# A change to a kernel

A Trainium2 kernel in raw Bass for eight cores. Each change is traced through the code before it is run; then its result is given, and at the end why.

## The inputs

From the reference program:

~~~python
D_MODEL = 1024
BATCH = 8
SEQ = 2048
DEPTH = 1
DEC_BATCH = 32
DEC_SEQ = 16
PAST_LEN = 1024
D_CONV = D_MODEL // 2
D_ATTN = D_MODEL - D_CONV
N_HEADS = 8
HEAD_DIM = D_ATTN // N_HEADS
CONV_WIDTH = 31
D_FF = -(-8 * D_MODEL // (3 * 256)) * 256
IN_COLS = 2 * D_CONV + 3 * D_ATTN + N_HEADS
Q_BLOCK = 128
EPS = 1e-6
NEG_INF = -1e30
def setup_inputs(seed: int = 0) -> dict:
    key = jax.random.key(seed)
    ks = jax.random.split(key, 24)
    def nrm(k, shape, scale):
        return jax.random.normal(k, shape, jnp.float32) * scale
    L = DEPTH
    return {
        'x_prompt': nrm(ks[0], (BATCH, SEQ, D_MODEL), 1.0),
        'x_sample': nrm(ks[1], (DEC_BATCH, DEC_SEQ, D_MODEL), 1.0),
        'cache_k': nrm(ks[2], (L, DEC_BATCH, PAST_LEN, N_HEADS, HEAD_DIM), 1.0),
        'cache_v': nrm(ks[3], (L, DEC_BATCH, PAST_LEN, N_HEADS, HEAD_DIM), 1.0),
        'cache_logf': jax.nn.log_sigmoid(2.0 + nrm(ks[4], (L, DEC_BATCH, PAST_LEN, N_HEADS), 1.0)),
        'state_conv': nrm(ks[5], (L, DEC_BATCH, CONV_WIDTH - 1, D_CONV), 0.5),
        'c_prompt': nrm(ks[6], (BATCH, D_MODEL), 1.0),
        'c_sample': nrm(ks[7], (DEC_BATCH, D_MODEL), 1.0),
        'w_ada': nrm(ks[8], (L, D_MODEL, 6 * D_MODEL), D_MODEL ** -0.5),
        'b_ada': nrm(ks[9], (L, 6 * D_MODEL), 0.02),
        'norm1_g': 1.0 + nrm(ks[10], (L, D_MODEL), 0.02),
        'w_in': nrm(ks[11], (L, D_MODEL, IN_COLS), D_MODEL ** -0.5),
        'b_f': 2.0 + nrm(ks[12], (L, N_HEADS), 0.5),
        'q_norm_g': 1.0 + nrm(ks[13], (L, N_HEADS, HEAD_DIM), 0.02),
        'k_norm_g': 1.0 + nrm(ks[14], (L, N_HEADS, HEAD_DIM), 0.02),
        'conv_w': nrm(ks[15], (L, CONV_WIDTH, D_CONV), CONV_WIDTH ** -0.5),
        'conv_b': nrm(ks[16], (L, D_CONV), 0.02),
        'conv_ln_g': 1.0 + nrm(ks[17], (L, D_CONV), 0.02),
        'conv_ln_b': nrm(ks[18], (L, D_CONV), 0.02),
        'w_out': nrm(ks[19], (L, D_MODEL, D_MODEL), D_MODEL ** -0.5),
        'norm2_g': 1.0 + nrm(ks[20], (L, D_MODEL), 0.02),
        'w_gate': nrm(ks[21], (L, D_MODEL, D_FF), D_MODEL ** -0.5),
        'w_up': nrm(ks[22], (L, D_MODEL, D_FF), D_MODEL ** -0.5),
        'w_down': nrm(ks[23], (L, D_FF, D_MODEL), D_FF ** -0.5),
    }
~~~

## The kernel

This version passes the check below. Parts that the changes do not touch are left out, as marked.

~~~python
from contextlib import ExitStack
import numpy as np
import concourse.bass as bass
import concourse.mybir as mybir
from concourse.bass_utils import run_bass_kernel_spmd
F32 = mybir.dt.float32
BF16 = mybir.dt.bfloat16
AF = mybir.ActivationFunctionType
ALU = mybir.AluOpType
AX = mybir.AxisListType
D = 1024
S = 2048
NT = 16
TS_ = 64
TT_ = S + TS_
DC = 512
NH = 8
HD = 64
CW = 31
DFF = 2816
NF = DFF // 128
PAST = 1024
EPS = 1e-6
IN_SPECS = dict(
# ... lines 25 to 30 left out
SMALL_A = dict(cT=(0, 40), b_adaT=(48, 48), n1gT=(96, 8), n2gT=(112, 8), bf_bc=(128, 8), ones=(144, 128))
SMALL_B = dict(gqk=(0, 1024), triU=(1024, 128), triLs=(1152, 128), triUb=(1280, 64), masks=(1344, 128),
               conv_wG=(1472, 128), conv_bT=(1600, 4), ln_gT=(1616, 4), ln_bT=(1632, 4))
SMALL_C = dict(ident=(0, 128), ones=(128, 128), maskd=(256, 128), delta=(384, 32))
OUT_SPECS = dict(
# ... lines 36 to 38 left out
class Events:
    def __init__(self, nc, stack, known):
        self.nc, self.stack, self.known = nc, stack, known
        self.sems, self.count, self.value = {}, {}, {}
    def sem(self, name):
        name = name.split(".")[0]
        if name not in self.sems:
            self.sems[name] = self.stack.enter_context(self.nc.semaphore(name))
        return self.sems[name]
    def sig(self, name, *key, by=1):
        s = name.split(".")[0]
        self.count[s] = self.count.get(s, 0) + by
        self.value[(name,) + key] = self.value["last", name] = self.count[s]
        return self.sem(name), by
    def at(self, name, *key):
        if not key and self.known:
            return self.sem(name), self.known["last", name]
        return self.sem(name), self.known[(name,) + key] if self.known else 1
def build_program():
    return emit(emit({})[1])[0]
def emit(known):
    nc = bass.Bass("TRN2", target_bir_lowering=False)
    I = {k: nc.dram_tensor(k, list(v), F32, kind="ExternalInput").ap() for k, v in IN_SPECS.items()}
    O = {k: nc.dram_tensor(k, list(v), F32, kind="ExternalOutput").ap() for k, v in OUT_SPECS.items()}
    x1s = nc.dram_tensor("x1_scratch", [16, 128, 8, 128], F32, kind="Internal").ap()
    x1ss = nc.dram_tensor("x1_scratch_s", [128, 8, 64], F32, kind="Internal").ap()
# ... lines 65 to 67 left out
    ARENA = 212736
    arena = st.enter_context(nc.sbuf_tensor("arena", [128, ARENA // 4], F32))
    ps = [st.enter_context(nc.psum_tensor(f"ps{i}", [128, 1024], F32)) for i in range(4)]
    def bank(b, n=512):
        return ps[b // 2][:, 512 * (b % 2):512 * (b % 2) + n]
    def bankb(b):
        return bank(b).bitcast(BF16)
    class Zone:
        def __init__(self, lo, hi):
            self.at, self.hi = lo, hi
# ... lines 78 to 94 left out
    gqk, triU, triLs, triUb, masks, conv_wG, conv_bT, ln_gT, ln_bT = (small_b[:, o:o + n] for o, n in SMALL_B.values())
    identb, onesb, maskd, delta = (small_c[:, o:o + n] for o, n in SMALL_C.values())
    cT = cT.rearrange("p (a b) -> p a b", a=8)
    sgc, siluT = z((8, 5), F32), z((8, 8), BF16)
# ... lines 99 to 133 left out
    ZB = z.at
# ... lines 135 to 140 left out
    z = Zone(62976, 119296)
    conv_w = z((4, 4, 8, 32), BF16)
    urep = [z((4, 544), BF16) for _ in range(5)]
    z.at = 94720
# ... lines 145 to 148 left out
    PT = [z((1024,), BF16) for _ in range(3)]
# ... lines 150 to 168 left out
    SIL = z.at
# ... lines 170 to 185 left out
    def rows(i):
        return 128 if i < 16 else 64
    def xbuf(t):
        if t < 4:
            return xpre[:, t]
        return xring[(t - 4) % 3] if t < 16 else xring[0].rearrange("p a b -> p (a b)")[:, 0:512].rearrange(
            "p (a b) -> p a b", a=8)
    def bc_tok(m):
        return m[:, :, 1:5].unsqueeze(3).to_broadcast([128, 8, 4, 16])
    def by_stream(ap):
        return ap.rearrange("p k (b t) -> p k b t", b=4)
    SQ_AT, SUM_AT, FIN_AT = (0, 2, 4, 5), (1, 3, 4, 5), (2, 4, 5, 6)
    W_ORDER = (0, 1, 2, 4, 3, 5, 6, 7)
# ... lines 199 to 206 left out
    NB = len(att)
    def pair(n):
        return 2 if n < 4 else 2 * (n % 2)
    def width(n):
        return sum(512 - 128 * f for c, f, o in att[n][2])
    RATE = [1, 1, 1, 1, 4]
    C0 = [6, 38, 70, 102, 139]
    def conv_end(j, c):
        return C0[j] + (8 * (c + 1) - 1) // RATE[j]
# ... lines 216 to 219 left out
    ST = {conv_end(j, 3) + 2: j for j in range(5)}
    LN_R = {conv_end(j, 3) + 5: j for j in range(5)}
    LN_C = {conv_end(j, 3) + 6 + c: (j, c) for j in range(5) for c in range(4)}
    CAT = {block_end[j, 2 * a + 1] + 2: (j, a) for j in range(4) for a in range(4)}
    UNIT = {18 + 15 * w: w for w in range(8)}
    MODS = {9 + 8 * g: 8 + g for g in range(16)}
    LAST = NB + 4
    def sum_bank(t):
        return 6 + t % 2 if t < 4 else (4, 5, 7, 7)[t % 4]
    def bank_of(*event):
        return known.get(("bank",) + event, 0)
    def sync_program(e):
        def load_x(t):
            if t >= 7:
                e.wait_ge(*at("h_lo", t - 3))
                e.wait_ge(*at("h_hi", t - 3))
            e.dma_start(out=xbuf(t), in_=I["xt"][t] if t < 16 else I["xst"]).then_inc(
                *sig(f"xp{t}" if t < 4 else f"x{(t - 4) % 3}", t, by=16))
# ... lines 238 to 245 left out
        def store_kv(i):
            R = rows(i)
            e.wait_ge(*at("kn", i))
            e.dma_start(out=O["kp"][128 * i:128 * i + 128, :] if i < 16 else O["ksm"], in_=kout[0:R]).then_inc(
                *sig("k_out", i, by=16))
            e.wait_ge(*at("vout", i))
            e.dma_start(out=O["vp"][128 * i:128 * i + 128, :] if i < 16 else O["vsm"], in_=vout[0:R]).then_inc(
                *sig("v_out", i, by=16))
# ... lines 254 to 309 left out
        def load_x1(j):
            if j == 4:
                e.dma_start(out=x1rS, in_=x1ss).then_inc(*sig("x1r2", by=16))
                return
            if j >= 2:
                e.wait_ge(*at("y", j - 2, 7))
            for t in range(4):
                e.dma_start(out=x1r[j % 2][:, t], in_=x1s[4 * j + t]).then_inc(*sig(f"x1r{j % 2}", j, by=16))
# ... lines 318 to 332 left out
    def gpsimd_program(e):
# ... lines 334 to 337 left out
        def tree(t, sq, sq_event, end):
            R = rows(t)
            v = sq if t < 16 else sq.rearrange("p a b -> p (a b)")[:, 0:512].rearrange("p (a b) -> p a b", a=8)
            e.wait_ge(*at(sq_event, t))
            e.tensor_tensor(out=v[:, 0:4], in0=v[:, 0:4], in1=v[:, 4:8], op=ALU.add).then_inc(*sig("pool.t4" + end, t))
            e.wait_ge(*at("pool.t4" + end, t))
            e.tensor_tensor(out=v[:, 0:2], in0=v[:, 0:2], in1=v[:, 2:4], op=ALU.add).then_inc(*sig("pool.t2" + end, t))
            e.wait_ge(*at("pool.t2" + end, t))
            e.tensor_tensor(out=v[:, 0], in0=v[:, 0], in1=v[:, 1], op=ALU.add).then_inc(*sig("pool.tree" + end, t))
# ... lines 347 to 363 left out
        def head_gain(i):
            R = rows(i)
            def gain(qk):
                e.wait_ge(*at("qk_act.rstd", i, qk))
                if i > 0:
                    e.wait_ge(*at(("qn", "kn")[qk], i - 1))
                elif qk == 1:
                    e.wait_ge(*at("pool.gq"))
                e.tensor_tensor(out=Gqk[0:R, 512 * qk:512 * qk + 512].rearrange("p (h d) -> p h d", h=NH),
                                in0=gqk[0:R, 512 * qk:512 * qk + 512].rearrange("p (h d) -> p h d", h=NH),
                                in1=nst[0:R, 2, 8 * qk:8 * qk + 8].unsqueeze(2).to_broadcast([R, NH, HD]),
                                op=ALU.mult).then_inc(*sig("pool.G", i, qk))
            gain(1)
# ... lines 377 to 403 left out
        def tap_weights(c):
            e.tensor_tensor(out=conv_w[:, c].rearrange("p g s m -> p (g s) m"),
                            in0=delta.unsqueeze(1).to_broadcast([128, 32, 32]),
                            in1=conv_wG[:, 32 * c:32 * c + 32].unsqueeze(2).to_broadcast([128, 32, 32]),
                            op=ALU.mult).then_inc(*sig("tap_w", c))
        def load_wa(g):
            if g > 8:
                e.wait_ge(*at("mod_mm", g - 1))
            e.dma_start(out=wa1, in_=I["w_ada"][g]).then_inc(*sig("wa_next", g, by=16))
        def load_cache(w):
            if w > 0:
                e.wait_ge(*at("s_sc", w - 1))
            e.dma_start(out=kc_, in_=I["ckT"][w // 2, w % 2]).then_inc(*sig("ck", w, by=16))
            if w > 0:
                e.wait_ge(*at("s_pv", w - 1))
            e.dma_start(out=vc_, in_=I["cvk"][w // 2, w % 2]).then_inc(*sig("cv_in", w, by=16))
# ... lines 420 to 428 left out
        for n in range(LAST):
# ... lines 430 to 439 left out
            if n - 1 in UNIT:
# ... lines 441 to 447 left out
                e.tensor_tensor(out=PTs.rearrange("p c a q -> p (c a q)").rearrange("p (m q) -> p m q", q=16), in0=Pf,
                                in1=Ecache[:, b, 4 * hf:4 * hf + 4, :].rearrange("p c h -> p (c h)").unsqueeze(2)
                                .to_broadcast([128, 32, 16]), op=ALU.mult).then_inc(*sig("PTs", w))
            if n - 4 in UNIT and UNIT[n - 4] < 7:
                load_cache(UNIT[n - 4] + 1)
# ... lines 453 to 466 left out
        def load_gu(g):
            if g >= 2:
                e.wait_ge(*at("up", 2 * (g - 2) + 1, 4))
            e.dma_start(out=wgu[g % 2], in_=I["w_gu"][g]).then_inc(*sig(f"wgu{g % 2}", g, by=16))
# ... lines 471 to 481 left out
    def scalar_program(e):
# ... lines 483 to 491 left out
        def square(t):
            e.wait_ge(*at(f"xp{t}" if t < 4 else f"x{(t - 4) % 3}", t))
            if t > 0:
                e.wait_ge(*at("ns", t - 1))
            sq = sqx if t < 16 else sqx.rearrange("p a b -> p (a b)")[:, 0:512].rearrange("p (a b) -> p a b", a=8)
            e.activation(out=sq, in_=xbuf(t), func=AF.Square).then_inc(*sig("xsq", t))
        def root(t, r, b, tag):
            R = rows(t)
            e.wait_ge(*at("ns" + tag, t))
            if t >= 2:
                e.wait_ge(*at("xr" + tag, t - 2))
            e.activation(out=r[:, 0:R], in_=bank(b)[:, 0:R], func=AF.Ln, scale=1.0 / D, bias=eps_t).then_inc(
                *sig("rstd_act.ln" + tag, t))
            e.wait_ge(*at("rstd_act.ln" + tag, t))
            e.activation(out=r[:, 0:R], in_=r[:, 0:R], func=AF.Exp, scale=-0.5).then_inc(*sig("rstd_act.r" + tag, t))
        def modulate_lo(t, src, dst, gA, gB, tag):
            if t == 16:
                return
            e.wait_ge(*at("xr" + tag, t))
            for k in range(4):
                e.activation(out=dst[:, k], in_=src[:, k], func=AF.Identity, scale=gA[:, k, 0:1],
                             bias=gB[:, k, 0:1]).then_inc(*sig("h_lo" + tag, t))
# ... lines 514 to 521 left out
        def glu(j, c):
            n = chunks[j][1]
            b = 2 * (c % 2) + 1
            e.wait_ge(*at("u_ps", j, c))
            if j + c > 0:
                e.wait_ge(*at("u", j - (c == 0), (c - 1) % 4))
            e.activation(out=sgt[:, 0:n], in_=bank(b)[:, 0:n], func=AF.Exp, scale=-1.0).then_inc(*sig("glu_act.exp", j, c))
            e.wait_ge(*at("glu_act.exp", j, c))
            e.activation(out=sgt[:, 0:n], in_=sgt[:, 0:n], func=AF.Ln, bias=one_t).then_inc(*sig("glu_act.ln", j, c))
            e.wait_ge(*at("glu_act.ln", j, c))
            e.activation(out=sgt[:, 0:n], in_=sgt[:, 0:n], func=AF.Exp, scale=-1.0).then_inc(*sig("glu_act.sig", j, c))
        def heads_q(i):
            e.wait_ge(*at("qk_t", i))
            e.copy(out=qT[0:70, :, 128 * i:128 * i + 128],
                   in_=bankb(5)[0:70].rearrange("p (h t) -> p h t", h=NH)).then_inc(*sig("qT", i))
        def head_square(i, qk):
            R = rows(i)
            e.wait_ge(*at(("q_ps", "k_ps")[qk], i))
            if i > 0:
                e.wait_ge(*at("qk_dve.ss", i - 1, qk))
            e.activation(out=sqk[0:R, 512 * qk:512 * qk + 512], in_=bank(2 * (i % 2) + qk)[0:R], func=AF.Square).then_inc(
                *sig("qk_act.sq", i, qk))
        def head_root(i, qk):
            R = rows(i)
            h8 = slice(8 * qk, 8 * qk + 8)
            e.wait_ge(*at("qk_dve.ss", i, qk))
            if i > 0:
                e.wait_ge(*at("pool.G", i - 1, qk))
            e.activation(out=nst[0:R, 1, h8], in_=nst[0:R, 0, h8], func=AF.Ln, scale=1.0 / HD, bias=eps_t[0:R]).then_inc(
                *sig("qk_act.ln", i, qk))
            e.wait_ge(*at("qk_act.ln", i, qk))
            e.activation(out=nst[0:R, 2, h8], in_=nst[0:R, 1, h8], func=AF.Exp, scale=-0.5).then_inc(
                *sig("qk_act.rstd", i, qk))
        for j in range(5):
            nxt = tiles_of[j + 1] if j < 4 else []
            for s in range(8):
                if s == 0:
                    R = rows(4 * j)
# ... lines 560 to 577 left out
                elif s - 4 < len(tiles_of[j]):
                    i = tiles_of[j][s - 4]
                    R = rows(i)
# ... lines 581 to 657 left out
    def vector_program(e):
# ... lines 659 to 661 left out
        def mod_add(g, b):
            e.wait_ge(*at("mod_mm", g))
            for cc in range(2):
                e.tensor_scalar(out=mod[:, g // 4, (g % 4) * 2 + cc, :], in0=bank(b)[:, cc * 8:cc * 8 + 5],
                                scalar1=b_adaT[:, g * 2 + cc:g * 2 + cc + 1], scalar2=None, op0=ALU.add).then_inc(
                    *sig("mod", g))
        def scale_rows(A, k, gT, name):
            e.scalar_tensor_tensor(out=A, in0=mod[:, k], scalar=1.0, in1=gT.unsqueeze(2).to_broadcast([128, 8, 5]),
                                   op0=ALU.add, op1=ALU.mult).then_inc(*sig(name))
        def times_root(t, src, dst, r, tag):
            R = rows(t)
            e.wait_ge(*at("rstd_act.r" + tag, t))
            if tag and t > 0:
                e.wait_ge(*at("h_hi2", t - 1))
                e.wait_ge(*at("h_lo2", t - 1))
            e.tensor_tensor(out=dst, in0=src, in1=r[:, 0:R].unsqueeze(1).to_broadcast([128, 8, R]), op=ALU.mult).then_inc(
                *sig("xr" + tag, t))
        def modulate_hi(t, src, dst, gA, gB, tag):
            e.wait_ge(*at("xr" + tag, t))
            if t < 16:
                for k in range(4, 8):
                    e.tensor_scalar(out=dst[:, k], in0=src[:, k], scalar1=gA[:, k, 0:1], scalar2=gB[:, k, 0:1],
                                    op0=ALU.mult, op1=ALU.add).then_inc(*sig("h_hi" + tag, t))
            else:
                e.tensor_tensor(out=by_stream(src), in0=by_stream(src), in1=bc_tok(gA), op=ALU.mult).then_inc(
                    *sig("h_hi.s" + tag))
                e.wait_ge(*at("h_hi.s" + tag))
                e.tensor_tensor(out=by_stream(dst), in0=by_stream(src), in1=bc_tok(gB), op=ALU.add).then_inc(
                    *sig("h_hi" + tag, t))
# ... lines 691 to 711 left out
        def heads_k(i):
            e.wait_ge(*at("qk_t", i))
            e.tensor_copy(out=kT[0:70, :, 128 * i:128 * i + 128],
                          in_=bankb(6)[0:70].rearrange("p (h t) -> p h t", h=NH)).then_inc(*sig("kT", i))
        for j in range(5):
# ... lines 717 to 719 left out
            R = rows(4 * j)
            for s in range(8):
                if s == 0:
# ... lines 723 to 725 left out
                    e.tensor_tensor(out=zt[0:R, 0:m], in0=bank(7)[0:R, 0:8 * m].rearrange("p (i h) -> p i h", h=NH),
                                    in1=bf_bc[0:R].unsqueeze(1).to_broadcast([R, m, NH]), op=ALU.add).then_inc(
                        *sig("lf_dve.z", j))
                if s == 0:
# ... lines 730 to 807 left out
        def sample_heads():
            e.wait_ge(*at("qk_t", 16))
            e.wait_ge(*at("qz0"))
            pq = bankb(7)[0:64, 0:512].rearrange("p (a two b q) -> p a two b q", a=4, two=2, b=4)
            pk = bankb(7)[0:64, 512:1024].rearrange("p (a two t) -> p a two t", a=4, two=2)
            for par in range(2):
                for a in range(4):
                    e.tensor_copy(out=qz[64 * par:64 * par + 64, a, :, par, :], in_=pq[:, a, par]).then_inc(
                        *sig("qk_s", par))
                e.tensor_copy(out=kTs[64 * par:64 * par + 64], in_=pk[:, :, par]).then_inc(*sig("qk_s", par))
        blk = 0
        for n in range(LAST):
# ... lines 820 to 868 left out
            if n < NB and block_end[att[n][0], att[n][1]] == n:
# ... lines 870 to 878 left out
                e.tensor_tensor(out=catT[(blk // 2) % 2][:, :, 64 * (h % 2):64 * (h % 2) + 64], in0=po[:, :, 0:64],
                                in1=rec.unsqueeze(2).to_broadcast([128, 4, 64]), op=ALU.mult).then_inc(*sig("o_n", blk))
                blk += 1
            if n in CAT:
# ... lines 883 to 906 left out
            if n == 15:
                e.wait_ge(*at("s_act.snew"))
                for par in range(2):
                    e.tensor_tensor(out=en32[0:64, :, :, par, :], in0=en32[0:64, :, :, par, :],
                                    in1=Enew[0:64].rearrange("p (a two) -> p a two", two=2)[:, :, par].unsqueeze(2)
                                    .unsqueeze(3).to_broadcast([64, 4, 4, 16]), op=ALU.mult).then_inc(*sig("s_dve.E"))
                e.wait_ge(*at("s_dve.E"))
                e.tensor_tensor(out=PTn[0:64].rearrange("p a b c d -> p a (b c d)"),
                                in0=en32[0:64].rearrange("p a b c d -> p a (b c d)"),
                                in1=masks[0:64].unsqueeze(1).to_broadcast([64, 4, 128]), op=ALU.mult).then_inc(
                    *sig("s_dve.P"))
            if n in LN_R:
                j = LN_R[n]
                n_ = chunks[j][1]
                e.wait_ge(*at("ysq", j, 3))
                for c in range(4):
                    e.tensor_tensor(out=yf[:, c, 0:n_], in0=yf[:, c, 0:n_], in1=mean_t[:, 0:n_],
                                    op=ALU.subtract).then_inc(*sig("ln_dve.sub", j, c))
                e.wait_ge(*at("ln_act.rstd", j))
                for c in range(4):
                    e.wait_ge(*at("ln_dve.sub", j, c))
                    e.tensor_tensor(out=yf[:, c, 0:n_], in0=yf[:, c, 0:n_], in1=rstd_t[:, 0:n_],
                                    op=ALU.mult).then_inc(*sig("ln_dve.norm", j, c))
        def norm2(t):
            src = x1[:, t] if t < 16 else x1S
            dst = xr2 if t < 16 else xr2.rearrange("p a b -> p (a b)")[:, 0:512].rearrange("p (a b) -> p a b", a=8)
            times_root(t, src, dst, rstd2[t % 2], "2")
            modulate_hi(t, dst, h2T[:, :, 128 * t:128 * t + rows(t)], A2, B2, "2")
        e.wait_ge(*at("mod", 23))
        for j in range(4):
            e.wait_ge(*at(f"x1_in{j}"))
            for blk in range(8):
                e.wait_ge(*at("mix", j, blk))
                xv = x1[:, 4 * j:4 * j + 4, blk, :]
                e.scalar_tensor_tensor(out=xv, in0=bank(bank_of("mix", j, blk)).rearrange("p (i t) -> p i t", i=4),
                                       scalar=G1[:, blk, 0:1], in1=xv, op0=ALU.mult, op1=ALU.add).then_inc(
                    *sig("x1", j, blk))
                if j > 0 and blk >= 4:
                    norm2(4 * (j - 1) + blk - 4)
        e.wait_ge(*at("mix", 4, 7))
        e.wait_ge(*at("x1_in4"))
        e.wait_ge(*at("h_hi2", 11))
        e.wait_ge(*at("h_lo2", 11))
        mS = xr2.rearrange("p a b -> p (a b)")[:, 0:512].rearrange("p (a b) -> p a b", a=8)
        e.tensor_tensor(out=by_stream(mS), in0=by_stream(bank(bank_of("mix", 4, 7)).rearrange("p (k t) -> p k t", k=8)),
                        in1=bc_tok(G1), op=ALU.mult).then_inc(*sig("x1S"))
        e.wait_ge(*at("x1S"))
        e.tensor_tensor(out=x1S, in0=mS, in1=x1S, op=ALU.add).then_inc(*sig("x1", 4, 0))
        e.wait_ge(*at("x1", 4, 0))
        for t in range(12, 17):
            norm2(t)
        k = 0
        for f in range(NF):
            for ci, (t0, n) in enumerate(chunks):
                e.wait_ge(*at("up", f, ci))
                e.wait_ge(*at("sil", f, ci))
                if f == 15 and ci == 0:
                    e.wait_ge(*at("x1_out"))
                e.tensor_tensor(out=hid[:, f, t0:t0 + n], in0=bank(bank_of("up", f, ci))[:, 0:n], in1=sil[k % 2][:, 0:n],
                                op=ALU.mult).then_inc(*sig("hid", f, ci))
                k += 1
        for j in (0, 1, 2, 4, 3):
            if j == 4:
                e.wait_ge(*at("down", 4, 7))
                e.wait_ge(*at("x1r2"))
                e.tensor_tensor(out=by_stream(yS),
                                in0=by_stream(bank(bank_of("down", 4, 7)).rearrange("p (k t) -> p k t", k=8)),
                                in1=bc_tok(G2), op=ALU.mult).then_inc(*sig("yS"))
                e.wait_ge(*at("yS"))
                e.tensor_tensor(out=yS, in0=yS, in1=x1rS, op=ALU.add).then_inc(*sig("y", 4, 0))
                continue
            e.wait_ge(*at(f"x1r{j % 2}", j))
            for blk in range(8):
                e.wait_ge(*at("down", j, blk))
                if blk >= 4 or j > 0:
                    jp = (j if blk >= 4 else j - 1, (blk - 4) % 8)
                    e.wait_ge(*at(f"y_out{blk % 4}", *jp))
                e.scalar_tensor_tensor(out=yo[blk % 4].rearrange("p (i t) -> p i t", i=4),
                                       in0=bank(bank_of("down", j, blk)).rearrange("p (i t) -> p i t", i=4),
                                       scalar=G2[:, blk, 0:1], in1=x1r[j % 2][:, :, blk, :], op0=ALU.mult,
                                       op1=ALU.add).then_inc(*sig("y", j, blk))
    def tensor_program(e):
        def mm(out, lhsT, rhs, start, stop):
            return e.matmul(out=out, lhsT=lhsT, rhs=rhs, start=start, stop=stop, skip_group_check=True)
        def modulation(g, wa, loaded, b, freed):
            if freed:
                e.wait_ge(*at(*freed))
            e.wait_ge(*at(*loaded))
            for cc in range(2):
                for kc in range(8):
                    m = mm(bank(b)[:, cc * 8:cc * 8 + 8], wa[:, kc, cc * 128:(cc + 1) * 128], siluT[:, kc, :], kc == 0,
                           kc == 7)
            m.then_inc(*sig("mod_mm", g))
        def norm_sum(t, sq, b, tag, *freed):
            R = rows(t)
            e.wait_ge(*at("pool.tree" + tag, t))
            if freed:
                e.wait_ge(*at(*freed))
            v = sq[:, 0, 0:R] if t < 16 else sq.rearrange("p a b -> p (a b)")[:, 0:64]
            mm(bank(b)[:, 0:R], ones, v, True, True).then_inc(*sig("ns" + tag, t))
        e.wait_ge(*at("consts"))
        e.wait_ge(*at("siluT"))
        for g in range(8):
            modulation(W_ORDER[g], wa8[W_ORDER[g]], ("wa_cast", g), 4 + g % 2, ("mod", W_ORDER[g - 2]) if g >= 2 else None)
            if g < 4:
                norm_sum(g, sqx, sum_bank(g), "", *(("rstd_act.ln", g - 2) if g >= 2 else ()))
        def channels(j, c):
            t0, n = chunks[j]
            if j == 0:
                e.wait_ge(*at(f"w_u{c}"))
            if c >= 2:
                e.wait_ge(*at("u", j, c - 2))
            elif j > 0:
                e.wait_ge(*at("qn", 4 * (j - 1) + c + 2))
            for ag in range(2):
                for kc in range(8):
                    m = mm(bank(2 * (c % 2) + ag)[:, 0:n], w_u[:, c, kc, 128 * ag:128 * ag + 128], hT[j % 2][:, kc, 0:n],
                           kc == 0, kc == 7)
            m.then_inc(*sig("u_ps", j, c))
        def qkv(j, c):
            i = 4 * j + c
            R = rows(i)
            hv = hT[j % 2][:, :, 128 * c:128 * c + R]
            if j == 0 and c == 0:
                e.wait_ge(*at("w_qk"))
                e.wait_ge(*at("w_vf"))
                e.wait_ge(*at("mod", 7))
            e.wait_ge(*(at("qn", i - 2) if c >= 2 else at("u", j, c + 2)))
            for qk in (1, 0):
                for kc in range(8):
                    m = mm(bank(2 * (i % 2) + qk)[0:R], hv[:, kc], w_qk[:, kc, 512 * qk:512 * qk + 512], kc == 0, kc == 7)
                m.then_inc(*sig(("q_ps", "k_ps")[qk], i))
            if c == 0 and j < 4:
                e.wait_ge(*at("rstd_act.ln", 4 * j + 4))
            elif i > 0:
                e.wait_ge(*at("vout", i - 1))
            for kc in range(8):
                m = mm(bank(4)[0:R], hv[:, kc], w_vf[:, kc, 0:512], kc == 0, kc == 7)
            m.then_inc(*sig("v_ps", i))
        def heads(i):
            e.wait_ge(*at("qn", i))
            e.wait_ge(*at("pool.Ks", i))
            if i > 0:
                e.wait_ge(*at("qT", i - 1))
                e.wait_ge(*at("kT", i - 1))
            else:
                e.wait_ge(*at("consts_b"))
            if i % 4 == 0 and i < 12:
                e.wait_ge(*at("rstd_act.ln", i + 5))
            for src, b in ((Qs, 5), (Ks, 6)):
                for h in range(NH):
                    m = e.transpose(out=bankb(b)[0:70, 128 * h:128 * h + 128], in_=src[i % 2][:, h, :], identity=identb)
            m.then_inc(*sig("qk_t", i))
        def forget(j):
            e.wait_ge(*at("h_hi", tiles_of[j][-1]))
            if j < 4:
                e.wait_ge(*at("h_lo", tiles_of[j][-1]))
            if j == 0:
                e.wait_ge(*at("w_vf"))
            if j < 4:
                e.wait_ge(*at("rstd_act.ln", 4 * j + 3))
            else:
                e.wait_ge(*at("aug_dve.cum", 3))
            for c, i in enumerate(tiles_of[j]):
                R = rows(i)
                for kc in range(8):
                    m = mm(bank(7)[0:R, 8 * c:8 * c + 8], hT[j % 2][:, kc, 128 * c:128 * c + R], w_vf[:, kc, 512:520],
                           kc == 0, kc == 7)
            m.then_inc(*sig("f_ps", j))
        for j in range(5):
            nxt = tiles_of[j + 1] if j < 4 else []
            forget(j)
            for s in range(8):
                if s < 4:
                    channels(j, s)
                    if s == 0 and j > 0:
                        heads(4 * j - 1)
                    if s == 2 and j < 4:
                        if j == 0:
                            e.wait_ge(*at("consts_2"))
                        e.wait_ge(*at("spre", 4 * j + 3))
                        e.wait_ge(*at("lf_dve.z", j))
                        mm(bank(7)[:, 32:64], triU, logf[:, 4 * j:4 * j + 4].rearrange("p i h -> p (i h)"), True, False)
                        mm(bank(7)[:, 32:64], ones, spre[:, 4 * j:4 * j + 4].rearrange("p i h -> p (i h)"), False,
                           True).then_inc(*sig("cum_ps", j))
                elif s - 4 < len(tiles_of[j]):
                    qkv(j, s - 4)
                    if s > 4:
                        heads(4 * j + s - 5)
                for c, t in enumerate(nxt):
                    if SUM_AT[c] == s:
                        norm_sum(t, sqx, sum_bank(t), "", *(("mod", 7) if j == 0 and c < 2 else ("vout", t - 5) if c == 0
                                                            else ("qT", t - 6) if c == 1 else ("aug_dve.cum", j) if c == 2
                                                            else ("rstd_act.ln", t - 1)))
        def scores(n):
            j, h, parts = att[n]
            b = pair(n)
            if n >= 6:
                e.wait_ge(*at("pt", n - 2))
            elif n == 0:
                e.wait_ge(*at("u", 4, 3))
                e.wait_ge(*at("qT", 15))
                e.wait_ge(*at("kT", 15))
            elif n == 4:
                e.wait_ge(*at("qn", 16))
            else:
                e.wait_ge(*at("pt", 3 if n == 5 else n - 1))
            for c, f, o in parts:
                q0 = 512 * j + 128 * f
                w = 512 - 128 * f
                diagonal = c >= 4 * j
                m = mm(bank(b, 1024)[:, o:o + w], kT[0:70, h, 128 * c:128 * c + 128], qT[0:70, h, q0:q0 + w], True,
                       not diagonal)
                if diagonal:
                    m = mm(bank(b, 1024)[:, o:o + 128], identb, maskd, False, True)
            m.then_inc(*sig("sc", n))
        def values(n, blk):
            j, h, parts = att[n]
            first = n == 0 or att[n - 1][0:2] != (j, h)
            po = bank(5 - blk % 2)
            if first:
                if blk >= 2:
                    e.wait_ge(*at("o_n", blk - 2))
                elif blk == 0:
                    e.wait_ge(*at("pool.V", 15))
                else:
                    e.wait_ge(*at("vout", 16))
            e.wait_ge(*at("pt", n))
            for c, f, o in parts:
                for q in range(f, 4):
                    m = mm(po[:, 65 * q:65 * q + 65], PT[n % 3][:, o + 128 * (q - f):o + 128 * (q - f) + 128],
                           Vaug[:, c, h, :], first, c == 4 * j + q)
                    first = False
            m.then_inc(*sig("pv", n))
        def taps(n, late):
            for j in range(5):
                s0 = (n - C0[j]) * RATE[j]
                if not 0 <= s0 < 32:
                    continue
                t0, w = chunks[j]
                for s in range(s0, min(s0 + RATE[j], 32)):
                    c, step = s // 8, s % 8
                    if (c > s0 // 8) != late:
                        continue
                    k = 4 * j + c
                    if step == 0:
                        if j == 0:
                            e.wait_ge(*at("tap_w", c))
                        if k > 0:
                            e.wait_ge(*at("yf", (k - 1) // 4, (k - 1) % 4))
                        e.wait_ge(*at(f"urep{k % 5}", j, c))
                    for g in range(4):
                        p = slice(32 * g, 32 * g + 32)
                        if j < 4:
                            m = mm(bank(6)[p], conv_w[:, c, g, step], urep[k % 5][:, g, 4 * step:4 * step + 512],
                                   step == 0, step == 7)
                        else:
                            u = urep[k % 5][:, g, 0:176].rearrange("p (b t) -> p b t", b=4)
                            m = mm(bank(6)[p, 0:64].rearrange("p (b t) -> p b t", b=4), conv_w[:, c, g, step],
                                   u[:, :, 4 * step:4 * step + 16], step == 0, step == 7)
                    if step == 7:
                        m.then_inc(*sig("cv", j, c))
        last = None
        blk = 0
        scores(0)
        for n in range(LAST):
            if n + 1 < NB:
                scores(n + 1)
            taps(n, False)
            if n == 2:
                e.wait_ge(*at("lf_dve.z", 4))
                e.wait_ge(*at("qn", 16))
                e.wait_ge(*at("pool.Ks", 16))
                for src, o in ((Qs, 0), (Ks, 512)):
                    for h in range(NH):
                        m = e.transpose(out=bankb(7)[0:64, o + 64 * h:o + 64 * h + 64], in_=src[0][0:64, h, 0:64],
                                        identity=identb[0:64, 0:64])
                m.then_inc(*sig("qk_t", 16))
                last = ("qk_s", 1)
            if n == 8:
                e.wait_ge(*at(*last))
                e.wait_ge(*at("s_pool.post", 0))
                mm(bank(7)[:, 0:256], triLs, clf.rearrange("p b c h -> p (b c h)"), True, False)
                mm(bank(7)[:, 0:256], ones, spost.rearrange("p b c h -> p (b c h)"), False, True)
                mm(bank(7)[0:64, 256:264], triUb[0:64], logf[0:64, 16], True, True).then_inc(*sig("s_pe.cache"))
                last = ("s_act.new",)
            if n == 13:
                e.wait_ge(*at(*last))
                for a in range(4):
                    m = mm(bank(7)[0:64, 128 * a:128 * a + 128], kTs[:, a], qz[:, a].rearrange("p b c d -> p (b c d)"),
                           True, True)
                m.then_inc(*sig("s_pe.snew"))
                last = ("s_act.snew",)
            if n in UNIT:
                w = UNIT[n]
                e.wait_ge(*at(*last))
                e.wait_ge(*at("ck", w))
                for c in range(4):
                    for a in range(4):
                        m = mm(bank(7)[:, 128 * c + 32 * a:128 * c + 32 * a + 32], kc_[:, a, 128 * c:128 * c + 128],
                               qz[:, a, w // 2].rearrange("p c d -> p (c d)"), True, True)
                m.then_inc(*sig("s_sc", w))
                last = ("s_act.P", w)
            if n in MODS:
                modulation(MODS[n], wa1, ("wa_next", MODS[n]), 7, last)
                last = ("mod", MODS[n])
            if n in ST:
                j = ST[n]
                w = chunks[j][1]
                e.wait_ge(*at(*last))
                e.wait_ge(*at("ybf", j, 3))
                for c in range(4):
                    m = mm(bank(7)[:, 0:w], onesb, ybf[:, c, 0:w], c == 0, c == 3)
                m.then_inc(*sig("st1", j))
                last = ("ln_dve.mean", j)
            if n - 1 in ST:
                j = ST[n - 1]
                w = chunks[j][1]
                e.wait_ge(*at(*last))
                e.wait_ge(*at("ysq", j, 3))
                for c in range(4):
                    m = mm(bank(7)[:, 0:w], onesb, ysq[:, c, 0:w], c == 0, c == 3)
                m.then_inc(*sig("st2", j))
                last = ("ln_dve.var", j)
            if n < NB:
                values(n, blk)
                if block_end[att[n][0], att[n][1]] == n:
                    blk += 1
            taps(n, True)
            if n in CAT:
                j, a = CAT[n]
                e.wait_ge(*at(*last))
                e.wait_ge(*at("o_n", 8 * j + 2 * a + 1))
                for q in range(4):
                    m = e.transpose(out=bankb(7)[:, 128 * q:128 * q + 128], in_=catT[(4 * j + a) % 2][:, q], identity=identb)
                m.then_inc(*sig("tr_cat", j, a))
                last = ("cat_a", j, a)
            if n - 4 in UNIT:
                w = UNIT[n - 4]
                b, hf = w // 2, w % 2
                e.wait_ge(*at(*last))
                e.wait_ge(*at("PTs", w))
                e.wait_ge(*at("cv_in", w))
                if w == 1:
                    e.wait_ge(*at("s_dve.P"))
                    e.wait_ge(*at("pool.V", 16))
                for a in range(4):
                    for c in range(4):
                        m = mm(bank(7)[:, 32 * a:32 * a + 32], vc_[:, c, 128 * a:128 * a + 128], PTs[:, c, a], c == 0,
                               hf == 0 and c == 3)
                    if hf == 1:
                        m = mm(bank(7)[:, 32 * a:32 * a + 32], Vnew[0:64, 128 * a:128 * a + 128],
                               PTn[0:64, a, b].rearrange("p c d -> p (c d)"), False, True)
                for c in range(4):
                    m = mm(bank(7)[:, 128:256], onesb, PTs[:, c].rearrange("p a q -> p (a q)"), c == 0, hf == 0 and c == 3)
                if hf == 1:
                    m = mm(bank(7)[:, 128:256].rearrange("p (a q) -> p a q", a=4), onesb[0:64],
                           PTn[0:64, :, b].rearrange("p a c d -> p a (c d)"), False, True)
                m.then_inc(*sig("s_pv", w))
                last = ("s_acc", w)
        ring, ring_free = [0], [("pt", NB - 1), ("pt", NB - 1), ("pt", NB - 1), ("pt", NB - 1), ("o_n", 31), ("o_n", 31)]
        def next_bank(freed_by, name, *key):
            b = ring[0] % 6
            ring[0] += 1
            e.wait_ge(*at(*ring_free[b]))
            ring_free[b] = freed_by
            ev.value[("bank", name) + key] = b
            return b
        def sum2(t):
            R = rows(t)
            e.wait_ge(*at("xsq2", t))
            if t >= 2:
                e.wait_ge(*at("rstd_act.ln2", t - 2))
            for k in range(8):
                v = sq2[t % 2][:, k] if t < 16 else sq2[0].rearrange("p a b -> p (a b)")[:, 64 * k:64 * k + 64]
                m = mm(bank(6 + t % 2)[:, 0:R], ones, v, k == 0, k == 7)
            m.then_inc(*sig("ns2", t))
        e.wait_ge(*at("w_o"))
        e.wait_ge(*at("cat_a", 3, 3))
        e.wait_ge(*at("cat_c", 4, 3))
        e.wait_ge(*at("s_dve.cat"))
        for j, (t0, n) in enumerate(chunks):
            b = next_bank(("x1", 4, 0), "mix", 4, 7) if j == 4 else None
            for blk in range(8):
                if j < 4:
                    b = next_bank(("x1", j, blk), "mix", j, blk)
                o = bank(b)[:, 0:512] if j < 4 else bank(b)[:, 64 * blk:64 * blk + 64]
                for kc in range(8):
                    cat = catC[:, kc, t0:t0 + n] if kc < 4 else qT[:, 2 * (kc - 4), t0:t0 + n] if j < 4 else catAs[:, kc - 4]
                    m = mm(o, w_o[:, kc, 128 * blk:128 * blk + 128], cat, kc == 0, kc == 7)
                if j < 4 or blk == 7:
                    m.then_inc(*sig("mix", j, blk))
                if 0 < j < 4 and blk >= 3 and blk < 7:
                    sum2(4 * (j - 1) + blk - 3)
        for f in range(NF):
            g, fo = f // 2, f % 2
            if fo == 0:
                e.wait_ge(*at(f"wgu{g % 2}", g))
            for ci, (t0, n) in enumerate(chunks):
                if f == 0:
                    e.wait_ge(*at("h_hi2", min(4 * ci + 3, 16)))
                    if ci < 4:
                        e.wait_ge(*at("h_lo2", 4 * ci + 3))
                for gu, name, freed_by in ((0, "gate", "sil"), (1, "up", "hid")):
                    b = next_bank((freed_by, f, ci), name, f, ci)
                    for kc in range(8):
                        m = mm(bank(b)[:, 0:n], wgu[g % 2][:, gu, kc, 128 * fo:128 * fo + 128], h2T[:, kc, t0:t0 + n],
                               kc == 0, kc == 7)
                    m.then_inc(*sig(name, f, ci))
# ... lines 1316 to 1319 left out
        for j in (0, 1, 2, 4, 3):
# ... lines 1321 to 1323 left out
            for blk in range(8):
# ... lines 1325 to 1327 left out
                for f in range(NF):
                    m = mm(o, wd[:, f, 128 * blk:128 * blk + 128], hid[:, f, t0:t0 + n], f == 0, f == NF - 1)
                if j < 4 or blk == 7:
                    m.then_inc(*sig("down", j, blk))
# ... lines 1332 to 1339 left out
_CACHE = {}
def _consts():
# ... lines 1342 to 1350 left out
    c["delta"] = np.tile(np.eye(32, dtype=np.float32), (4, 1))
# ... lines 1352 to 1354 left out
def _packed(cols, parts):
    out = np.zeros((128, cols), np.float32)
    for (o, n), v in parts:
        v = np.asarray(v, np.float32)
        out[0:v.shape[0], o:o + n] = v.reshape(v.shape[0], n)
    return out
def kernel(x_prompt, x_sample, cache_k, cache_v, cache_logf, state_conv, c_prompt, c_sample,
           w_ada, b_ada, norm1_g, w_in, b_f, q_norm_g, k_norm_g, conv_w, conv_b, conv_ln_g,
           conv_ln_b, w_out, norm2_g, w_gate, w_up, w_down):
    f = lambda a: np.ascontiguousarray(np.asarray(a, dtype=np.float32))
# ... lines 1365 to 1371 left out
    def fm(v, nch):
        return f(np.asarray(v).reshape(nch, 128).T)
    def by_row(w):
        w = np.asarray(w)
        return w.reshape(w.shape[0] // 128, 128, w.shape[1]).transpose(1, 0, 2)
# ... lines 1377 to 1379 left out
    tiled = lambda v: np.tile(np.asarray(v).reshape(1, -1), (128, 1))
    sb_ = dict(cst, gqk=np.concatenate([tiled(q_norm_g[0]), tiled(k_norm_g[0])], 1),
               conv_wG=np.pad(np.asarray(conv_w[0]), ((0, 1), (0, 0))).reshape(8, 4, 16, 32).transpose(
                   1, 3, 2, 0).reshape(128, 128),
               conv_bT=fm(conv_b[0], 4), ln_gT=fm(conv_ln_g[0], 4), ln_bT=fm(conv_ln_b[0], 4))
# ... lines 1385 to 1410 left out
    R = res.results
# ... lines 1412 to 1424 left out
~~~

## The check

Each version is built for the chip and then run in the instruction-level simulator with its race detector on. The run must end, and the outputs must be finite and agree with the reference within bounds. A version can fail by a data race, a semaphore race, a deadlock, NaN or inf, wrong values, a read of memory that it has not written, or a refusal by the build. The simulator fills memory that was never written with NaN and refuses most reads of bytes that still belong to an earlier tile.

## Change 1, to the kernel above

~~~diff
--- before.py
+++ after.py
@@ -1111,6 +1111,9 @@
                 e.wait_ge(*at("qn", 16))
             else:
                 e.wait_ge(*at("pt", 3 if n == 5 else n - 1))
+            if n >= 6:
+                for _ in range(2):
+                    mm(bank(b), identb, conv_w[:, 0].rearrange("p g s m -> p (g s m)")[:, 0:512], True, True)
             for c, f, o in parts:
                 q0 = 512 * j + 128 * f
                 w = 512 - 128 * f
~~~

### Trace

1. One hunk, inside `scores(n)`. For `n >= 6` it puts two `mm(bank(b), identb, conv_w[:, 0]...[:, 0:512], True, True)` after the bank wait and before the score matmuls. It touches PSUM bank `b = pair(n)`, `identb`, and the first 512 columns of `conv_w[:, 0]`. No semaphore is added or incremented.

2. Shapes and operands. `conv_w = z((4, 4, 8, 32), BF16)`; `conv_w[:, 0]` flattens to 4*8*32 = 1024 columns, and 512 are taken. `identb` is 128 columns and already serves as a bf16 stationary operand with `maskd`. The output is 128 x 512 fp32, exactly one 2 KiB bank. Both inputs lie in SBUF. Legality closes.

3. Can the dummy overwrite scores not yet consumed? At n = 6, `pair(6)` = 0, and `e.wait_ge(*at("pt", n - 2))` waits for pt 4, the previous user of banks 0 and 1. At n = 7, `pair` = 2 and pt 5 is the previous user of banks 2 and 3. At n = 100 the wait is pt 98, on bank 0 again. The dummy follows the same wait as the real scores, so the bank is free.

4. Can the dummy's result leak into scores? Each part begins with a matmul whose start flag is True, which overwrites its own columns. The diagonal `mm(..., identb, maskd, False, True)` adds onto columns its immediately preceding matmul wrote. The Trainium skill's PSUM page says a first-in-group matmul clears the bank's written bits and overwrites. Matmuls start and complete in program order on this engine, so the dummy lands first. Columns outside the parts hold dummy data, but `pt` needs only the part columns; its printed body is absent. Values look unaffected, even if the dummy read garbage.

5. Who writes `conv_w[:, 0]`, and when does the tensor engine know? The writer is GpSimd: `tap_weights(c)` writes `conv_w[:, c]` and signals `sig("tap_w", c)`. The tensor engine's only printed wait on it is in `taps`: `if step == 0: if j == 0: e.wait_ge(*at("tap_w", c))`. With `C0[0] = 6` and `RATE[0] = 1`, c = 0 and step = 0 occurs at n = 6.

6. Running the main loop: `scores(0)`; then for each n, `scores(n + 1)` precedes `taps(n, False)`.
 - n = 5: `scores(6)` issues the dummies; `taps(5)` gives s0 = -1 and is skipped, so no `tap_w` wait has occurred.
 - n = 6: `scores(7)` issues two more dummies, and only then does `taps(6, False)` wait for tap_w 0.
 - n = 7: `scores(8)` follows that wait.
 So four dummy matmuls read `conv_w[:, 0]` ahead of the wait.

7. Does an earlier wait order them instead? Before `scores(6)` the tensor engine has waited on pool.V 15 in `values(0)`, on pool.Ks 16 and qn 16 at n = 2, and on pt up to 4. None is `tap_w`, a separate semaphore. These could cover it only if GpSimd had finished `tap_weights(0)` before signalling one of them, or before a signal that their engines had waited for. The call site is in the left-out part of `gpsimd_program`. The Trainium skill's GPSIMD page also warns that consecutive Pool instructions are no barrier between its cores. No printed line supplies the missing edge.

8. Which way would the missing edge show? GpSimd writes and TensorE reads the same SBUF bytes with no printed order between them. The product is overwritten, so wrong values or NaN in outputs are less likely than a report of unordered accesses.

9. The other end of the life of `conv_w`. Job 4 taps run from n = 139 to `conv_end(4, 3)` = 139 + 31 // 4 = 146. If parts are packed to 1024 columns, a head needs 2, 4, 6, 8 units for j = 0..3, about 20 * 8 = 160 units. Scores after 147 would then read the weights beyond their former last use. Whether a later load reuses offset 62976 before attention ends is in left-out lines; that is a second possible hazard, unsettled.

10. Weighing: bank ownership, flags, shapes and values close. No wait was added, so a cyclic deadlock has no new source. The fault met first is the read of `conv_w[:, 0]` by `scores(6)` and `scores(7)` ahead of the `tap_w` wait. A pass would require a hidden order in the unseen GpSimd code. The forecast is a data race.

Verdict before the run: it fails with a data race (chance of passing: 17 in 100).

### Result

The version failed with a data race.

~~~text
RaceCondition: Single-core race (core 0)
READ(arena) without proper synchronization with prior op WRITE(arena) which is Pool instruction #169, but this READ is only synchronized with Pool instructions through #167.
Prior Instruction I-2934 :  PL TensorTensor out=[dt.bfloat16@arena_set+31488:[[106368, 128], [1, 1024]]] in=[dt.bfloat16@arena_set+4224:[[106368, 128], [0, 32], [1, 32]], dt.float32@arena_set+1744:[[53184, 128], [1, 32], [0, 32]]] op=AluOpType.mult  update:S[tap_w]++1
Current Instruction I-6529 :  PE Matmult out=[dt.float32@ps0_set:[[1024, 128], [1, 512]]] in=[dt.bfloat16@arena_set+31488:[[106368, 128], [1, 512]], dt.bfloat16@arena_set+3840:[[106368, 128], [1, 128]]] start_tensor_calc=True stop_tensor_calc=True tile_size=(128, 128) tile_position=(0, 0) 
~~~

## Trying a fix

Steps 5 and 6: Pool #169, the tap_w write of conv_w[:, 0], is read by PE I-6529 from scores, ordered only through Pool #167. The dummies need operands already ordered for their whole use; kT and qT also remove step 9's late reads, which a tap_w wait would leave.

~~~diff
--- before.py
+++ after.py
@@ -1114,5 +1114,6 @@
             if n >= 6:
                 for _ in range(2):
-                    mm(bank(b), identb, conv_w[:, 0].rearrange("p g s m -> p (g s m)")[:, 0:512], True, True)
+                    mm(bank(b), kT[0:70, h, 128 * parts[0][0]:128 * parts[0][0] + 128],
+                       qT[0:70, h, 512 * j:512 * j + 512], True, True)
             for c, f, o in parts:
                 q0 = 512 * j + 128 * f
~~~

The n = 0 waits on qT 15 and kT 15 precede every dummy. The key chunk is one the unit reads anyway, and the query columns belong to the head still being scored, before its transposed output can replace them. Both dummies stay, fill one bank of 512 columns, and add no wait, so no deadlock. The remaining risk is a left-out writer that reuses a head's early query columns before its last unit, which is unlikely. Chance of passing: 91 in 100.

The patched version passed the check.

The run confirms that the dummies pass once they read `kT` and `qT`; the patched version was not run on a chip. The patch cures the fault without adding order and keeps both dummies, but contracts over 70 partitions, not 128. A `tap_w` wait in `scores(6)` is another place to mend the reported pair, not run. The late reads of `conv_w` rest on left-out lines; no run showed them as a fault.

## Why change 1 failed

The rule comes from the message and the code: a read of what another engine wrote needs a wait that covers the write, even when its result is discarded. Before the change, the matmuls in `taps` were the printed readers of `conv_w`, and the wait at `step == 0` came before the first of them. `scores` read `kT` and `qT`, for which it had waited at n = 0.

On a chip the engines are unsynchronised, so the read can meet a half-written operand. Yet the score matmuls with start set overwrite the bank's used columns, so the outputs should not change: checker only, not run.

The trace in hindsight. The forecast was right, for the real cause. Steps 5 to 7 decided it. Step 7 left open whether an unseen Pool order covers the write; the message settles that it does not. Its remark on Pool's cores was not needed.

The counts of steps 2 and 9 hold: 1024 columns, 512 taken, 146 for the last tap trip, 160 units if parts pack fully. Step 9 rested on an assumed packing and left-out lines. No run tested its doubt about late reads of `conv_w`, and the patched version does not have it, since the dummies no longer read `conv_w`.

To carry over. When an added instruction reads a buffer another engine writes, find a wait on the reader's own queue that covers that write, directly or through another engine's wait, and check that it comes before the new read's first trip, even if the result is discarded.
